# A change to a kernel

A Trainium2 kernel in raw Bass. Each change is traced through the code before it is run; then its result is given, and at the end why.

## The inputs

From the reference program:

~~~python
D_MODEL = 1024
BATCH = 1
SEQ = 256
DEPTH = 1
RET_HEADS = 8
RET_DK = 64
RET_DV = 128
DN_HEADS = 8
DN_DK = 128
DN_DV = 128
CHUNK = 128
SHORT_CONV = 4
FFN_CONV = 3
D_FF = 2816
ROPE_BASE = 10000.0
EPS = 1e-6
GN_EPS = 1e-5
RET_QK = RET_HEADS * RET_DK
RET_V = RET_HEADS * RET_DV
DN_QK = DN_HEADS * DN_DK
DN_V = DN_HEADS * DN_DV
SPLITS = (RET_QK, RET_QK, RET_V, RET_V, DN_QK, DN_QK, DN_V, DN_V, DN_HEADS, DN_HEADS, D_MODEL, D_MODEL)
D_IN = sum(SPLITS)
DN_CONV_CH = 2 * DN_QK + DN_V
DEPTH_2 = 2
N_META = 16
N_MIXERS = 2
EXPAND = 2
D_INNER = EXPAND * D_MODEL
RMS_EPS = 1e-6
N_RWKV_LAYERS = (DEPTH_2 + 1) // 2
N_MLA_LAYERS = DEPTH_2 // 2
RWKV_HEAD = 64
RWKV_HEADS = D_INNER // RWKV_HEAD
DECAY_LORA = 64
AAA_LORA = 64
RWKV_WIDTHS = (D_INNER, D_INNER, D_INNER, D_INNER, DECAY_LORA, AAA_LORA)
N_LERP = len(RWKV_WIDTHS)
RWKV_IN = sum(RWKV_WIDTHS)
GN_EPS_2 = 64e-5
MLA_HEADS = 16
QK_NOPE = 128
QK_ROPE = 64
V_HEAD = 128
Q_LORA = 512
KV_LORA = 256
Q_BLOCK = 128
def setup_inputs(seed=0):
    out = dict(first_inputs(seed))
    for name, value in second_inputs(seed + 1).items():
        if name != "x":
            out[name + "_2"] = value
    return out
def setup_inputs(seed=0):
    import zlib
    import numpy as np
    out = dict(_drawn_inputs(seed))
    spreads = {}
    factors = {'ffn_conv_b': 3.617,
     'rwkv_k_k_2': 3.21,
     'rwkv_ln_w_2': 2.977,
     'mla_q_norm_2': 5.043,
     'mla_kv_norm_2': 3.786,
     'rwkv_ln_b_2': 3.705}
    for name, (base, spread) in spreads.items():
        noise = np.random.default_rng([zlib.crc32(name.encode()), seed]).standard_normal(out[name].shape)
        drawn = base * np.exp(spread * noise) if base else spread * noise
        out[name] = __import__('jax').numpy.asarray(drawn.astype(out[name].dtype))
    for name, factor in factors.items():
        out[name] = (out[name] * factor).astype(out[name].dtype)
    return out
~~~

## The kernel

This version passes the check below. Parts that the changes do not touch are left out, as marked.

~~~python
from contextlib import ExitStack
import numpy as np
import concourse.bass as bass
from concourse import mybir
F32 = mybir.dt.float32
F32R = mybir.dt.float32r
ALU = mybir.AluOpType
ACT = mybir.ActivationFunctionType
AX_X = mybir.AxisListType.X
P = 128
D = 1024
DT = D // P
T1 = 256
META = 16
T2 = T1 + META
H1 = 8
CH = 128
DFF = 2816
FT = DFF // P
RH = 32
RN = 64
PAIRS = RH // 2
RCH = [(0, META), (META, CH), (META + CH, CH)]
# ... lines 24 to 26 left out
LEVELS = 7
# ... lines 28 to 36 left out
CB = 16
UB = 8
HALVES = 3
SLOTS = 6
# ... lines 41 to 45 left out
def weight_order():
# ... lines 47 to 50 left out
    def wide(w, k, off):
# ... lines 52 to 77 left out
    for h in range(AH):
        if h % 2 == 0:
            order += [("mla_w_q_up_2", k * P, [(h * 192 + 128, 64), (h * 192 + 320, 64)]) for k in range(4)]
        order += [("mla_w_q_up_2", k * P, [(h * 192, P)]) for k in range(4)]
        order += [("mla_w_kv_up_2", k * P, [(h * 256, P)]) for k in range(2)]
# ... lines 83 to 94 stand in the diff
    n = RW_AHEAD + sum(RW_OUTS) * p + sum(FILL[x] for x in names[:names.index(slot) + 1])
    return min(n, sum(RW_OUTS) * PAIRS)
# ... lines 97 to 101 left out
for _l in range(1, LEVELS):
# ... lines 103 to 119 left out
NVEC = _at
def constants():
# ... lines 122 to 127 left out
    half = (i // 64) == (j // 64)
# ... lines 129 to 140 left out
    for h in range(H1):
        sel[h, h] = 1
# ... lines 143 to 149 stand in the diff
    starts = [t for t, _ in RCH]
    out["reset"] = np.broadcast_to(~np.isin(np.arange(T2), starts) * 1.0, (P, T2))
    inv = (f(10000.0) ** (-np.arange(0, 64, 2, dtype=f) / f(64))).astype(f)
# ... lines 153 to 160 left out
    out["amask"] = m
    m = np.zeros((P, T2))
# ... lines 163 to 168 stand in the diff
    d = np.arange(T1)[None, :] - np.arange(P)[:, None]
    t = np.where(d >= 0, np.exp(lg[:, None, None] * np.maximum(d, 0)), 0) * 0.125
    return t.transpose(1, 0, 2).reshape(P, -1).astype(np.float32)
CONST = constants()
COFF, _at = {}, 0
for _name, _v in CONST.items():
# ... lines 175 to 181 stand in the diff
            return ctx.enter_context(nc.sbuf_tensor(name, shape, F32))
        sems = {}
        def S(name):
            if name not in sems:
                sems[name] = ctx.enter_context(nc.semaphore(name))
            return sems[name]
        loaded = [S(f"weights_loaded{i}") for i in range(SLOTS)]
        ring = sb("ring", [P, SLOTS * CB * P])
# ... lines 190 to 192 left out
        con = sb("con", [P, NCONST])
# ... lines 194 to 198 left out
        def part(name, shape, dtype=F32R):
# ... lines 200 to 219 left out
        taken = [0]
        def area(at, *dims):
            n = int(np.prod(dims))
            assert at + n <= ARENA, (at, n)
            v = arena[:, at:at + n]
            if len(dims) == 2:
                v = v.rearrange("p (a b) -> p a b", a=dims[0])
            elif len(dims) == 3:
                v = v.rearrange("p (a b c) -> p a b c", a=dims[0], b=dims[1])
            elif len(dims) == 4:
                v = v.rearrange("p (a b c d) -> p a b c d", a=dims[0], b=dims[1], c=dims[2])
            taken[0] = at + n
            return v
# ... lines 233 to 275 left out
        xs = area(0, 4, DT, T2)
        dx = area(8704, DT, T2)
# ... lines 278 to 286 stand in the diff
        ar = area(taken[0], 2, 2, T2)
        bk = area(taken[0], 2, T2)
        GG = area(taken[0], 2, 4, 4 * P)
        G0 = area(taken[0], 2, 2, 4 * META)
# ... lines 291 to 293 left out
        sqf = sq[:, :, :].rearrange("p a b -> p (a b)")
        uf = u[:, :, :].rearrange("p a b -> p (a b)")
# ... lines 296 to 312 stand in the diff
        ckvn = area(taken[0], 2, T2)
        kr = area(taken[0], 2, T2)
# ... lines 315 to 326 left out
        bank = [ctx.enter_context(nc.psum_tensor(f"bank{i}", [P, 512], F32)) for i in range(8)]
        def C(name, n=P, rows_=P):
            return con[0:rows_, COFF[name]:COFF[name] + n]
        def V(name, t, rows_=P):
# ... lines 331 to 342 stand in the diff
        block = ctx.enter_context(nc.Block())
        outputs = gemm_sizes()
# ... lines 345 to 369 left out
        def unit(i):
            at = unit_start[i] % (CB * SLOTS) * P
            hi, lo = (w_hi1, w_lo1) if i < first_units else (w_hi2, w_lo2) if i < ffn_end else (w_hi3, w_lo3)
            return ring[:, at:at + UB * P], hi[:, i % HALVES, :], lo[:, i % HALVES, :], unit_start[i] // CB
        def split_lo(engine, ops, i, signal):
            whole, hi, lo, c = unit(i)
# ... lines 376 to 379 left out
        def _(sp):
            sp.dma_start(h[:, :, META:], xT).then_inc(S("x_loaded"), 16)
            first = COFF["mean128"]
# ... lines 383 to 404 left out
        def _(pe):
# ... lines 406 to 408 left out
            def weights(width=1):
# ... lines 410 to 414 left out
                at = (b % (CB * SLOTS)) * P
# ... lines 416 to 430 left out
            def project_split(x_hi, x_lo, kt, signal=None, base=0, T=T1):
                b = free_bank()
                for k in range(kt):
# ... lines 434 to 440 left out
                    hi, lo = [x[:, j * P:(j + 1) * P] for x in unit(i)[1:3]]
# ... lines 442 to 530 left out
                ins = nc.tensor.matmul(bank[3][:, 8 * j:8 * j + 8], rows[0:8, r, c * CH:(c + 1) * CH], C("ident", 8, 8),
                                       start=True, stop=True)
# ... lines 533 to 562 left out
                    nc.tensor.transpose(bank[7][:, m * P:(m + 1) * P], conv[:, hd, t], C("ident"))
# ... lines 564 to 568 left out
                    ins = nc.tensor.transpose(bank[6][:, m * P:(m + 1) * P], conv[:, 16 + hd, t], C("ident"))
# ... lines 570 to 576 left out
                        ins = nc.tensor.transpose(bank[3][:, m * P:(m + 1) * P], Ud[:, m, :], C("ident"))
# ... lines 578 to 635 left out
            pe.wait_ge(S("lerped"), 1)
# ... lines 637 to 646 left out
            def fill(upto):
                while filled[0] < upto:
                    q, k = divmod(filled[0], sum(RW_OUTS))
                    j = 0
                    while k >= RW_OUTS[j]:
                        k -= RW_OUTS[j]
                        j += 1
                    if k == 0:
                        if q == 0 and j in (R_K, R_R):
                            pe.wait_ge(S("lerped"), 2 if j == R_K else 3)
                        if q == 0 and j in (R_V, R_G):
                            pe.wait_ge(S("lerped_pool"), 1 if j == R_V else 2)
                        if j == R_KK:
                            pe.wait_ge(S("rw_kk2"), q + 1)
                        if j == R_BONUS:
                            pe.wait_ge(S("rw_feats"), q + 1)
# ... lines 663 to 670 stand in the diff
                        x = xs[:, {R_K: 0, R_R: 1, R_V: 2, R_G: 3}[j], k, :]
                        ins = nc.tensor.matmul(b[:, 0:T2], weights(), x, start=k == 0, stop=k == DT - 1)
                    if k == RW_OUTS[j] - 1:
                        ins.then_inc(S("proj_done"), 1)
                    filled[0] += 1
            def grams(p, c):
# ... lines 677 to 688 stand in the diff
                    ins = nc.tensor.transpose(bank[b][0:n, j * P:(j + 1) * P], src[:, t0:t0 + n], C("ident"))
# ... lines 690 to 694 left out
            def chain_z(p, c):
                t0, n = RCH[c]
# ... lines 697 to 705 left out
                if c >= 1:
                    nc.tensor.matmul(bank[7][:, t], S0, ar[:, p % 2, 1, t], start=True, stop=False).then_inc(S("rw_s0_read"), 1)
# ... lines 708 to 716 stand in the diff
                t0, n = RCH[c]
                t = slice(t0, t0 + n)
# ... lines 719 to 728 left out
            def center(p):
                pe.wait_ge(S("rw_ys"), p + 1)
                nc.tensor.matmul(bank[5][:, 0:T2], C("center64"), ys, start=True, stop=True).then_inc(S("rw_centered"), 1)
            def variance(p):
                pe.wait_ge(S("rw_sq"), p + 1)
# ... lines 734 to 745 stand in the diff
                grams(p, 2)
                fill(fill_end(p, "grams"))
# ... lines 748 to 756 stand in the diff
                pe.wait_ge(S("rw_toks_taken"), 3 * p + 1)
                to_tokens(p, 0, 5)
# ... lines 759 to 794 stand in the diff
                    fill(fill_end(p, f"delta{l}"))
                if p >= 1:
                    center(p - 1)
            pe.wait_ge(S("rw_step"), 7 * PAIRS)
            variance(PAIRS - 2)
            pe.wait_ge(S("rw_pair_done"), PAIRS - 1)
# ... lines 801 to 806 left out
            pe.wait_ge(S("rw_pair_done"), PAIRS)
# ... lines 808 to 815 left out
            nc.tensor.matmul(bank[3][:, 0:T2], C("perm"), kr[:, 0, :], start=True, stop=True).then_inc(S("kr_swapped"), 1)
# ... lines 817 to 855 left out
                    ins = nc.tensor.transpose(o, src, C("ident", n, n))
# ... lines 857 to 889 left out
        def _(act):
            taken_n = [0]
            chain = [0]
            def link(ins):
                chain[0] += 1
                ins.then_inc(S("act_chain"), 1)
                act.wait_ge(S("act_chain"), chain[0])
# ... lines 897 to 916 left out
            def split_hi(upto):
                while split[0] < min(upto, len(unit_start)):
                    i = split[0]
                    split[0] += 1
                    whole, hi, _, c = unit(i)
# ... lines 922 to 1013 left out
            for g in range(4):
# ... lines 1015 to 1047 left out
                nc.scalar.activation(vn1, bank[4][:, 0:256], ACT.Copy).then_inc(S("dn_v1_taken"), 1)
# ... lines 1049 to 1060 left out
            for t in range(DT):
                act.wait_ge(S("u_tile"), DT + t + 1)
                nc.scalar.activation(u_hi[:, t, :], u[:, t, 0:T1], ACT.Copy).then_inc(S("u_hi_ready"), 1)
# ... lines 1064 to 1075 left out
                if m >= 1:
                    up_silu(m - 1)
# ... lines 1078 to 1095 stand in the diff
                elif j in (R_W, R_A):
                    i = j - R_W
                    take(gin[:, q % 2, i, :], ACT.Tanh, n=T2, bias=half_bias[:, i * PAIRS + q:i * PAIRS + q + 1], scale=0.5)
                elif j == R_KK:
                    if q >= 1:
                        act.wait_ge(S("rw_feats"), q)
# ... lines 1102 to 1108 left out
                else:
# ... lines 1110 to 1115 left out
                    nc.scalar.activation(gtanh, bank[i % 2][:, 0:T2], ACT.Tanh, scale=0.5).then_inc(S("proj_taken"), 1)
            def take_until(n):
                while took[0] < outs_at(n):
                    take_rwkv(*divmod(took[0], 8))
                    took[0] += 1
            def exponentials(q):
# ... lines 1122 to 1125 left out
                nc.scalar.activation(Wp, dd, ACT.Exp, scale=-DECAY_C).then_inc(S("rw_w"), 1)
            def chain_z(p, c):
                n = RCH[c][1]
                act.wait_ge(S("rw_z"), 3 * p + c + 1)
                nc.scalar.activation(Zs[0:n, :], bank[5][0:n, 0:P], ACT.Copy).then_inc(S("rw_z_taken"), 1)
            def chain_sa(p, c):
# ... lines 1132 to 1135 left out
                nc.scalar.activation(nSA[0:n, :], bank[6][0:n, 0:P], ACT.Copy).then_inc(S("rw_sa_taken"), 1)
            def take_ys(p):
# ... lines 1138 to 1140 left out
                nc.scalar.activation(ys, bank[7][:, 0:T2], ACT.Copy).then_inc(S("rw_ys"), 1)
# ... lines 1142 to 1146 left out
            def deviation(p):
                act.wait_ge(S("rw_var"), p + 1)
# ... lines 1149 to 1164 stand in the diff
                    if c == 0:
                        take_until(fill_end(p, "first"))
# ... lines 1167 to 1169 left out
                    nc.scalar.activation(tok[0:n, p % 2, c, 2, :], b[0:n, 256:384], ACT.Copy, scale=-1.0)\
                        .then_inc(S("rw_toks_taken"), 1)
# ... lines 1172 to 1186 stand in the diff
                    if l == 3 and p + 1 < PAIRS:
                        exponentials(p + 1)
# ... lines 1189 to 1201 left out
            act.wait_ge(S("rw_pair_done"), PAIRS)
# ... lines 1203 to 1275 left out
        def _(dve):
            chain = [0]
            V_ = nc.vector
            def link(ins):
                chain[0] += 1
                ins.then_inc(S("dve_chain"), 1)
                dve.wait_ge(S("dve_chain"), chain[0])
# ... lines 1283 to 1308 left out
            for s, first in enumerate((8, 0, 16)):
                ahead = 8 + 8 * (s + 1) + 2
# ... lines 1311 to 1475 left out
            V_.tensor_tensor(dx[:, :, 1:], u[:, :, 0:T2 - 1], u[:, :, 1:], ALU.subtract).then_inc(S("dx_ready"), 1)
# ... lines 1477 to 1479 left out
            for row, dst in ((4, xs_wa[:, 0]), (5, xs_wa[:, 1]), (1, xs[:, 0]), (0, xs[:, 1])):
# ... lines 1481 to 1483 left out
                if row != 4:
                    ins.then_inc(S("lerped"), 1)
            dve.wait_ge(S("lerped"), 3)
            dve.wait_ge(S("lerped_pool"), 2)
            p0 = n0 + 8 + 1
# ... lines 1489 to 1497 left out
            def chain_state(p, c):
                dve.wait_ge(S("rw_state"), 2 * p + c + 1)
                if c == 1:
                    link(V_.tensor_tensor(S0, S0, bank[5][:, 0:P], ALU.add))
                elif p >= 1:
# ... lines 1503 to 1547 stand in the diff
                    scale_norm(p - 2)
                for i, c in enumerate((1, 2, 0)):
                    n = RCH[c][1]
# ... lines 1551 to 1585 stand in the diff
                chain_state(PAIRS - 1, c)
            scale_norm(PAIRS - 1)
            finish(PAIRS - 1)
            n1 = p0 + 8 * PAIRS
            def post(layer):
# ... lines 1591 to 1594 left out
                for t in range(DT):
                    if t == 0:
                        dve.wait_ge(S("proj_taken"), (n1, n_all)[layer])
                    link(V_.scalar_tensor_tensor(out=mixed[:, t, :], in0=mixed[:, t, :], scalar=V("norm_post_2", 8 * layer + t),
                                                 in1=rs[:, :], op0=ALU.mult, op1=ALU.mult))
                    V_.tensor_tensor(h[:, t, :], h[:, t, :], mixed[:, t, :], ALU.add).then_inc(S("h_tile"), 1)
# ... lines 1601 to 1612 left out
            V_.tensor_tensor(kr[:, 1, :], kr[:, 1, :], kr[:, 0, :], ALU.add).then_inc(S("kr_ready"), 1)
# ... lines 1614 to 1672 left out
        def _(pool):
            for i in range(1, first_units, 2):
                split_lo(pool, nc.gpsimd, i, "w_lo_odd")
            for g in range(4):
                pool.wait_ge(S("dn_A"), g + 1)
                for l in range(LEVELS):
                    if l >= 2:
                        pool.wait_ge(S("dn_y"), 6 * g + l - 2) if l >= 3 else pool.wait_ge(S("dn_step"), 7 * g + 1)
                    nc.gpsimd.tensor_tensor(AMd[:, l % 2], ATd, over(levels[:, l, :], 4), ALU.mult).then_inc(S("dn_mask"), 1)
                    if l >= 1:
                        if l >= 3:
                            pool.wait_ge(S("dn_delta"), 6 * g + l - 2)
                        nc.gpsimd.memset(parts(Yd[l % 2], l, 1), 0.0).then_inc(S("dn_y_zero"), 1)
# ... lines 1686 to 1692 left out
                    nc.gpsimd.tensor_tensor(prod_lo[:, m - 1, :], prod[:, m - 1, :], prod_hi[:, m - 1, :].bitcast(F32), ALU.subtract)\
                        .then_inc(S("prod_split"), 1)
# ... lines 1695 to 1700 stand in the diff
                ins.then_inc(S("scaled_pool"), 1)
# ... lines 1702 to 1729 stand in the diff
def gemm_sizes():
    n = [DT] * 8 + [0, 4 * DT] * 2 + [DT] * 56 + [DT] * 24 + [DT] * (2 * FT) + [FT] * 8
    n += [DT]
    for p in range(PAIRS):
        n += [DT, 0, 0, DT, 0, DT, 0, DT]
    n += [IT] * 8 + [DT] * 7 + [0, 0, 8] * 4
    for hd in range(AH):
        n += ([4] if hd % 2 == 0 else []) + [4, 2, DT]
    return n + [IT] * 8
def kernel(**inputs):
# ... lines 1740 to 1744 left out
    for b, (w, r0, pieces) in enumerate(weight_order()):
        at = 0
# ... lines 1747 to 1749 left out
    vecs = np.zeros((P, NVEC), np.float32)
# ... lines 1751 to 1757 left out
    consts = np.concatenate([v.astype(np.float32) for v in CONST.values()], axis=1)
    arrays = {
# ... lines 1760 to 1763 left out
        "consts": consts,
# ... lines 1765 to 1770 stand in the diff
    args = [nc.dram_tensor(k, v.shape, F32, kind="ExternalInput").ap() for k, v in arrays.items()]
    out = nc.dram_tensor("outT", (P, DT, T1), F32, kind="ExternalOutput").ap()
# ... lines 1773 to 1776 left out
~~~

## The check

Each version is built for the chip and then run in the instruction-level simulator with its race detector on. The run must end, and the outputs must be finite and agree with the reference within bounds. A version can fail by a data race, a semaphore race, a deadlock, NaN or inf, wrong values, a read of memory that it has not written, or a refusal by the build. The simulator fills memory that was never written with NaN and refuses most reads of bytes that still belong to an earlier tile.

## Change 1, to the kernel above

~~~diff
--- before.py
+++ after.py
@@ -83,12 +83,12 @@
         order += outs("mla_w_in_2", MLA_G, [h], DT)
     order += outs("mla_w_out_2", 0, range(8), IT)
     return order
-R_K, R_W, R_A, R_R, R_KK, R_V, R_BONUS, R_G = range(8)
-RW_OUTS = (8, 1, 1, 8, 1, 8, 1, 8)
-RW_AHEAD = 8 + 1 + 1 + 1 + 8 + 3
-FILL = {"start1": 2, "start2": 3, "bonus": 1, "grams": 4, "gram0": 4, "first": 4}
+R_W, R_A, R_K, R_R, R_KK, R_V, R_BONUS, R_G = range(8)
+RW_OUTS = (1, 1, 8, 8, 1, 8, 1, 8)
+RW_AHEAD = 1 + 1 + 8 + 8 + 1 + 7
+FILL = {"start": 1, "bonus": 1, "grams": 4, "gram0": 4, "first": 4}
 for _l in range(1, LEVELS):
-    FILL.update({f"t{_l}": 2, f"y{_l}": 0, f"delta{_l}": 1})
+    FILL.update({f"y{_l}": 2, f"delta{_l}": 2 if _l <= 4 else 1})
 assert sum(FILL.values()) == sum(RW_OUTS), sum(FILL.values())
 def fill_end(p, slot):
     names = list(FILL)
@@ -143,7 +143,8 @@
     out["sel"] = sel.reshape(P, -1)
     for name, n in (("mask_rw", P), ("mask_rw0", META)):
         m = np.zeros((P, 4, n))
-        m[:n, 0] = m[:n, 2] = (i > j)[:n, :n]
+        m[:n, 0] = -1.0 * ((i == j + 1) & (i % 2 == 1))[:n, :n]
+        m[:n, 2] = (i > j)[:n, :n]
         m[:n, 3] = (i >= j)[:n, :n]
         m[:, 1] = -m[:, 3]
         out[name] = m.reshape(P, -1)
@@ -163,6 +164,13 @@
     m[:META, 256:] = np.where(j >= i, 0, neg)[:META, :META]
     out["amask2"] = m
     return out
+def pair_masks():
+    i, j = np.arange(P)[None, :], np.arange(P)[:, None]
+    same = (i // 64) == (j // 64)
+    out = [same & ((i % 64) >> l == (j % 64) >> l) for l in range(1, LEVELS)]
+    i = np.arange(META)[None, :]
+    out += [(i // 8 == j // 8) & ((i % 8) >> l == (j % 8) >> l) for l in range(1, 4)]
+    return np.concatenate(out, axis=1).astype(np.float32)
 def decay_table():
     g = 1.0 - 2.0 ** (-5.0 - np.arange(H1, dtype=np.float32))
     lg = np.log(g.astype(np.float64))
@@ -175,7 +183,7 @@
     COFF[_name] = _at
     _at += _v.shape[1]
 NCONST = _at
-def build(nc, xT, metaT, wstream, vecs, consts, decays, wdbda, wlora, outT):
+def build(nc, xT, metaT, wstream, vecs, consts, decays, wdbda, wlora, pmasks, outT):
     ctx = ExitStack()
     with ctx:
         def sb(name, shape):
@@ -278,9 +286,9 @@
         xs_wa = area(8704 + 2176, 2, DT, T2)
         yo = area(8704, PAIRS, T2)
         cs, dd, Wc, kk2, sdk, kp = [area(13056 + i * T2, T2) for i in range(6)]
-        Wi, Wp, tk, kkn = cs, dd, kk2, sdk
+        Wi, Wp, kkn = cs, dd, sdk
         bonv = area(14688, 3, T2)
-        lo = area(taken[0], T2)
+        lo = area(taken[0], 2, T2)
         gin = area(taken[0], 2, 5, T2)
         gate = area(taken[0], 3, T2)
         wl = area(taken[0], INNER)
@@ -296,17 +304,27 @@
         def four(flat, at):
             return flat[:, at:at + 4 * P].rearrange("p (a b) -> p a b", a=4)
         Ur = [four(uf, 0), four(uf, 512)]
-        Tr = uf[:, 1024:1280].rearrange("p (a b) -> p a b", a=4)
-        Yr = [four(uf, 1536), four(sqf, 0)]
-        AMr = [four(sqf, 512), four(sqf, 1024)]
+        Tr = uf[:, 1024:1280].rearrange("p (a b) -> p a b", a=2)
+        T0 = uf[:, 1280:1408]
+        W0 = uf[:, 1408:1424]
+        U0 = [uf[:, 1424 + 32 * i:1456 + 32 * i].rearrange("p (a b) -> p a b", a=2) for i in range(2)]
+        Wr = uf[:, 1536:1792].rearrange("p (a b) -> p a b", a=2)
+        A20p = uf[:, 1792:1952]
+        A20 = uf[:, 1952:1984].rearrange("p (a b) -> p a b", a=2)
+        Up = [sqf[:, 512 * i:512 * i + 512].rearrange("p (h g n) -> p h g n", h=2, g=4) for i in range(2)]
+        A2r = four(sqf, 1024)
         Zs, nSA = sqf[:, 1536:1664], sqf[:, 1664:1792]
         S0 = uf[:, 2048:2176]
         ys = sqf[:, 1792:1792 + T2]
         half_bias = sqf[:, 2064:2064 + 2 * PAIRS]
         gtanh = area(taken[0], T2)
-        T0, Y0, = [area(taken[0], 2, META) for _ in range(2)]
-        U0 = [area(taken[0], 2, META) for _ in range(2)]
-        AM0 = [area(taken[0], 2, META) for _ in range(2)]
+        levels = con[:, COFF["levels"]:COFF["levels"] + LEVELS * P].rearrange("p (l n) -> p l n", l=LEVELS)
+        pmask = levels[:, 1:, :]
+        pmask0 = area(taken[0], 3, META)
+        A2p = area(taken[0], 2, 4, 64)
+        U0w = area(taken[0], 2, 160)
+        U0p = [U0w[:, i, 0:2 * META].rearrange("p (h g n) -> p h g n", h=2, g=2) for i in range(2)]
+        tk = area(taken[0], T2)
         cq = area(0, 4, T2)
         ckv = area(taken[0], 2, T2)
         cqn = area(taken[0], 4, T2)
@@ -331,12 +349,19 @@
             return vec[0:rows_, VOFF[name] + t:VOFF[name] + t + 1]
         def eps_col(i):
             return con[:, COFF["eps"] + i:COFF["eps"] + i + 1]
-        levels = con[:, COFF["levels"]:COFF["levels"] + LEVELS * P].rearrange("p (l n) -> p l n", l=LEVELS)
         sel = con[:, COFF["sel"]:COFF["sel"] + H1 * P].rearrange("p (l n) -> p l n", l=H1)
         def parts(ap, l, odd):
             return ap.rearrange("p m (b e s) -> p m b e s", e=2, s=1 << l)[:, :, :, odd, :]
         def packed(ap, l):
             return ap.rearrange("p (m b s) -> p m b s", m=4, s=1 << l)
+        def after(ap, l, odd):
+            return ap.rearrange("p h g n -> p h (g n)").rearrange("p h (x e s) -> p x h e s", e=2, s=1 << l)[:, :, :, odd, :]
+        def halves(ap, l):
+            return ap.rearrange("p g n -> p (g n)").rearrange("p (x h s) -> p x h s", h=2, s=1 << l)
+        def first_halves(ap):
+            return ap.rearrange("p h g n -> p h (g n)").rearrange("p h (g x s) -> p g x h s", g=ap.shape[2], s=2)
+        def by_bit1(ap):
+            return ap.rearrange("p g (x h s) -> p g x h s", h=2, s=2)
         def over(ap, n):
             r, c = ap.shape
             return ap.unsqueeze(1).to_broadcast([r, n, c])
@@ -663,8 +688,7 @@
                         current[0] = free_bank()
                     b = current[0]
                     if j in (R_W, R_A):
-                        r = slice(64 * (j - R_W), 64 * (j - R_W) + 64)
-                        ins = nc.tensor.matmul(b[:, 0:T2], wl[r, q * P:(q + 1) * P], lo[r, :], start=True, stop=True)
+                        ins = nc.tensor.matmul(b[:, 0:T2], wl[:, q * P:(q + 1) * P], lo[:, j - R_W, :], start=True, stop=True)
                     elif j in (R_KK, R_BONUS):
                         ins = nc.tensor.matmul(b[:, 0:T2], C("ones64"), kk2 if j == R_KK else tk, start=True, stop=True)
                     else:
@@ -677,12 +701,22 @@
                 t0, n = RCH[c]
                 t = slice(t0, t0 + n)
                 banks = ((5, 6), (2, 3), (4, 7))[c]
+                at = 256 if c == 0 else 0
                 for i in range(2):
                     for j in range(2):
                         r = slice(64 * j, 64 * j + 64)
-                        ins = nc.tensor.matmul(bank[banks[j]][0:n, i * 2 * n:(i + 1) * 2 * n], bk[r, i, t], ar[r, p % 2, :, t],
+                        ins = nc.tensor.matmul(bank[banks[j]][:, at + i * 2 * n:at + (i + 1) * 2 * n], bk[r, i, t0:t0 + P],
+                                               ar[r, p % 2, :, t], start=True, stop=True)
+                ins.then_inc(S("rw_grams"), 1)
+            def turned_grams(p):
+                for c in (1, 2, 0):
+                    t0, n = RCH[c]
+                    at = (320, 0, P)[c]
+                    for j in range(2):
+                        r = slice(64 * j, 64 * j + 64)
+                        ins = nc.tensor.matmul(bank[5 + j][:, at:at + n], ar[r, p % 2, 0, t0:t0 + P], bk[r, 0, t0:t0 + n],
                                                start=True, stop=True)
-                ins.then_inc(S("rw_grams"), 1)
+                ins.then_inc(S("rw_turned"), 1)
             def to_tokens(p, c, b):
                 t0, n = RCH[c]
                 for j, src in enumerate((gin[:, p % 2, 4, :], bk[:, 1, :], bk[:, 0, :])):
@@ -708,9 +742,10 @@
             def chain_sa(p, c):
                 n = RCH[c][1]
                 pe.wait_ge(S("rw_z_taken"), 3 * p + c + 1)
+                pe.wait_ge(S("rw_even"), 6 * p + 6)
                 for j in range(2):
                     f = slice(64 * j, 64 * j + 64)
-                    inv = U0[p % 2][0:n, j, :] if c == 0 else Ur[p % 2][:, 2 * (c - 1) + j, :]
+                    inv = U0[p % 2][0:n, j, 0:n] if c == 0 else Ur[p % 2][:, 2 * (c - 1) + j, :]
                     ins = nc.tensor.matmul(bank[6][0:n, f], inv, Zs[0:n, f], start=True, stop=True)
                 ins.then_inc(S("rw_sa"), 1)
             def chain_y(p, c):
@@ -734,12 +769,12 @@
                 nc.tensor.matmul(bank[6][:, 0:T2], C("mean64"), sqr, start=True, stop=True).then_inc(S("rw_var"), 1)
             pe.wait_ge(S("proj_taken"), pn[0])
             pe.wait_ge(S("wl_loaded"), 16)
+            pe.wait_ge(S("rw_zeroed"), 3)
             fill(RW_AHEAD)
             for p in range(PAIRS):
-                fill(fill_end(p, "start1"))
+                fill(fill_end(p, "start"))
                 if p >= 2:
                     variance(p - 2)
-                fill(fill_end(p, "start2"))
                 fill(fill_end(p, "bonus"))
                 pe.wait_ge(S("rw_feats"), p + 1)
                 grams(p, 1)
@@ -748,9 +783,10 @@
                 if p >= 2:
                     pe.wait_ge(S("rw_normed"), p - 1)
                 grams(p, 0)
+                turned_grams(p)
                 fill(fill_end(p, "gram0"))
-                am, U, Y = AMr, Ur[p % 2], Yr
                 pe.wait_ge(S("rw_grams_taken"), 3 * p + 3)
+                pe.wait_ge(S("rw_turned_taken"), p + 1)
                 to_tokens(p, 1, 5)
                 to_tokens(p, 2, 6)
                 fill(fill_end(p, "first"))
@@ -759,36 +795,34 @@
                 for l in range(1, LEVELS):
                     short = l < 4
                     pe.wait_ge(S("rw_step"), 7 * p + l)
-                    for m in range(4):
-                        ins = nc.tensor.transpose(bank[3][:, m * P:(m + 1) * P], U[:, m, :], C("ident"))
+                    if l >= 2:
+                        pe.wait_ge(S("rw_even"), 6 * p + l - 1)
+                    U, small = Up[l % 2], U0p[l % 2]
+                    for g in range(2):
+                        ins = nc.tensor.transpose(bank[3][:, g * P:(g + 1) * P], U[:, 0, 2 * g:2 * g + 2, :].rearrange("p a b -> p (a b)"),
+                                                  C("ident"))
                     if short:
-                        for j in range(2):
-                            ins = nc.tensor.transpose(bank[2][0:META, 320 + j * META:320 + (j + 1) * META], U0[p % 2][0:META, j, :],
-                                                      C("ident", META, META))
+                        ins = nc.tensor.transpose(bank[3][:, 2 * P:3 * P], U0w[:, l % 2, 0:P], C("ident"))
                     ins.then_inc(S("rw_t"), 1)
-                    fill(fill_end(p, f"t{l}"))
-                    pe.wait_ge(S("rw_mask"), 7 * p + l + 1)
-                    pe.wait_ge(S("rw_t_taken"), 6 * p + l)
-                    for m in range(4):
-                        ins = nc.tensor.matmul(bank[2][:, m * 64:(m + 1) * 64], am[l % 2][:, m, :], Tr[:, m, :], start=True, stop=True)
+                    pe.wait_ge(S("rw_packed"), 6 * p + l)
+                    for g in range(2):
+                        ins = nc.tensor.matmul(bank[2][:, g * P:(g + 1) * P], A2p[:, l % 2, 2 * g:2 * g + 2, :].rearrange("p a b -> p (a b)"),
+                                               U[:, 1, 2 * g:2 * g + 2, :], start=True, stop=True)
                     if short:
-                        for j in range(2):
-                            ins = nc.tensor.matmul(bank[2][0:META, 256 + j * META:256 + (j + 1) * META], AM0[l % 2][0:META, j, :],
-                                                   T0[0:META, j, :], start=True, stop=True)
+                        ins = nc.tensor.matmul(bank[2][:, 2 * P:2 * P + META], A20p[:, META * (l - 1):META * (l - 1) + P], small[:, 1],
+                                               start=True, stop=True)
                     ins.then_inc(S("rw_y"), 1)
                     if l == 1:
                         pe.wait_ge(S("rw_toks_taken"), 3 * p + 3)
                     if p >= 1:
                         (chain_z, chain_y)[(l - 1) % 2](p - 1, (l - 1) // 2)
                     fill(fill_end(p, f"y{l}"))
+                    pe.wait_ge(S("rw_t_taken"), 6 * p + l)
                     pe.wait_ge(S("rw_y_taken"), 6 * p + l)
-                    for m in range(4):
-                        ins = nc.tensor.matmul(bank[4][:, m * 64:(m + 1) * 64], Y[l % 2][:, m, :],
-                                               parts(U[:, m:m + 1, :], l, 1)[:, 0], start=True, stop=True)
+                    for g in range(2):
+                        ins = nc.tensor.matmul(bank[4][:, g * P:(g + 1) * P], Tr[:, g, :], Wr[:, g, :], start=True, stop=True)
                     if short:
-                        for j in range(2):
-                            ins = nc.tensor.matmul(bank[4][0:META, 256 + j * META:256 + (j + 1) * META], Y0[0:META, j, :],
-                                                   U0[p % 2][0:META, j, :], start=True, stop=True)
+                        ins = nc.tensor.matmul(bank[4][:, 2 * P:2 * P + META], T0, W0, start=True, stop=True)
                     ins.then_inc(S("rw_delta"), 1)
                     if p >= 1 and l % 2 == 1:
                         chain_sa(p - 1, (l - 1) // 2)
@@ -1078,18 +1112,24 @@
             up_silu(FT - 1)
             take_for_sum(down, DT)
             act.dma_start(wl, wlora).then_inc(S("wl_loaded"), 16)
+            wide = (LEVELS - 1) * P
+            act.dma_start(pmask, pmasks[:, 0:wide].rearrange("p (a b) -> p a b", a=LEVELS - 1)).then_inc(S("pmask_loaded"), 16)
+            act.dma_start(pmask0, pmasks[:, wide:].rearrange("p (a b) -> p a b", a=3)).then_inc(S("pmask_loaded"), 16)
             norm_of_h(2 * DT, T2)
             act.wait_ge(S("proj_done"), taken_n[0] + 1)
             i = taken_n[0]
             taken_n[0] += 1
-            nc.scalar.activation(lo[0:64, :], bank[i % 2][0:64, 0:T2], ACT.Tanh)
-            nc.scalar.activation(lo[64:128, :], bank[i % 2][64:128, 0:T2], ACT.Copy).then_inc(S("proj_taken"), 1)
+            act.wait_ge(S("lo_zeroed"), 2)
+            nc.scalar.activation(lo[0:64, 0, :], bank[i % 2][0:64, 0:T2], ACT.Tanh)
+            nc.scalar.activation(lo[64:128, 1, :], bank[i % 2][64:128, 0:T2], ACT.Copy).then_inc(S("proj_taken"), 1)
             took = [0]
             def take_rwkv(q, j):
+                if j == R_W and q >= 2:
+                    act.wait_ge(S("rw_feats"), q - 1)
+                if j == R_V and q >= 2:
+                    act.wait_ge(S("rw_toks_taken"), 3 * q - 3)
+                    act.wait_ge(S("rw_bonus_taken"), q - 1)
                 if j == R_K:
-                    if q >= 2:
-                        act.wait_ge(S("rw_toks_taken"), 3 * q - 3)
-                        act.wait_ge(S("rw_bonus_taken"), q - 1)
                     take(gin[:, q % 2, 2, :], n=T2)
                     act.wait_ge(S("proj_taken"), taken_n[0])
                     nc.scalar.activation(kk2, gin[:, q % 2, 2, :], ACT.Square, scale=V("rwkv_k_k_2", q)).then_inc(S("rw_kk2"), 1)
@@ -1149,16 +1189,43 @@
                 if p >= 1:
                     act.wait_ge(S("rw_pair_done"), p)
                 nc.scalar.activation(sdn, bank[6][:, 0:T2], ACT.Sqrt, bias=eps_col(2)).then_inc(S("rw_sd"), 1)
+            def pack(p, l):
+                nc.scalar.activation(A2p[:, l % 2].rearrange("p m (b s) -> p m b s", s=1 << l), parts(A2r, l, 0), ACT.Copy)\
+                    .then_inc(S("rw_packed"), 1)
+            def keep_even(p, l):
+                if l == 3:
+                    nc.scalar.activation(U0[p % 2][0:META, :, 0:8], U0p[l % 2][0:META, 0], ACT.Copy)
+                elif l < 3:
+                    nc.scalar.activation(after(U0p[(l + 1) % 2][0:META], l, 0), halves(U0p[l % 2][0:META, 0], l), ACT.Copy)
+                if l == LEVELS - 1:
+                    ins = nc.scalar.activation(Ur[p % 2][:, :, 0:64], Up[l % 2][:, 0], ACT.Copy)
+                else:
+                    ins = nc.scalar.activation(after(Up[(l + 1) % 2], l, 0), halves(Up[l % 2][:, 0], l), ACT.Copy)
+                ins.then_inc(S("rw_even"), 1)
             act.wait_ge(S("half_bias_ready"), 1)
-            take_until(10)
+            act.wait_ge(S("rw_zeroed"), 3)
+            take_until(2)
             exponentials(0)
             take_until(RW_AHEAD)
             for p in range(PAIRS):
                 if p >= 2:
                     square(p - 2)
-                take_until(fill_end(p, "start1"))
+                take_until(fill_end(p, "start"))
                 if p >= 2:
                     deviation(p - 2)
+                take_until(fill_end(p, "grams"))
+                act.wait_ge(S("rw_turned"), p + 1)
+                if p >= 1:
+                    act.wait_ge(S("rw_delta"), 6 * p)
+                for j in range(2):
+                    nc.scalar.activation(A20[0:META, j, :], bank[5 + j][0:META, 320:320 + META], ACT.Copy)
+                    ins = nc.scalar.activation(A2r[:, j::2, :], bank[5 + j][:, 0:2 * P].rearrange("p (a b) -> p a b", a=2), ACT.Copy)
+                ins.then_inc(S("rw_turned_taken"), 1)
+                for l in range(1, 4):
+                    nc.scalar.activation(A20p[0:META, META * (l - 1):META * l].rearrange("p (m b s) -> p m b s", m=2, s=1 << l),
+                                         parts(A20[0:META], l, 0), ACT.Copy)
+                act.wait_ge(S("rw_turned_taken"), p + 1)
+                pack(p, 1)
                 take_until(fill_end(p, "gram0"))
                 for i, c in enumerate((1, 2, 0)):
                     n = RCH[c][1]
@@ -1172,15 +1239,12 @@
                 for l in range(1, LEVELS):
                     act.wait_ge(S("rw_t"), 6 * p + l)
                     if l < 4:
-                        nc.scalar.activation(T0[0:META].rearrange("p a b -> p (a b)"), bank[2][0:META, 320:352], ACT.Copy)
-                    nc.scalar.activation(packed(Tr.rearrange("p a b -> p (a b)"), l), parts(bank[3][:, :].rearrange("p (a b) -> p a b", a=4), l, 0),
-                                         ACT.Copy).then_inc(S("rw_t_taken"), 1)
-                    take_until(fill_end(p, f"t{l}"))
-                    act.wait_ge(S("rw_y"), 6 * p + l)
-                    act.wait_ge(S("rw_y_zero"), 6 * p + l)
-                    if l < 4:
-                        nc.scalar.activation(Y0[0:META].rearrange("p a b -> p (a b)"), bank[2][0:META, 256:288], ACT.Copy)
-                    nc.scalar.activation(parts(Yr[l % 2], l, 0), packed(bank[2][:, 0:256], l), ACT.Copy).then_inc(S("rw_y_taken"), 1)
+                        nc.scalar.activation(T0[:, 0:META], bank[3][:, 2 * P:2 * P + META], ACT.Copy)
+                    nc.scalar.activation(Tr, bank[3][:, 0:2 * P].rearrange("p (a b) -> p a b", a=2), ACT.Copy)\
+                        .then_inc(S("rw_t_taken"), 1)
+                    keep_even(p, l)
+                    if l + 1 < LEVELS:
+                        pack(p, l + 1)
                     if p >= 1 and l % 2 == 1:
                         chain_z(p - 1, (l - 1) // 2)
                     take_until(fill_end(p, f"y{l}"))
@@ -1503,45 +1567,55 @@
                     dve.wait_ge(S("rw_s0_read"), 2 * p)
                 V_.scalar_tensor_tensor(out=S0, in0=S0 if c else bank[5][:, 0:P], scalar=fcol[:, p % 3, c:c + 1], in1=C("ones64"),
                                         op0=ALU.mult, op1=ALU.mult).then_inc(S("rw_state_taken"), 1)
-            def feats_decay(q):
+            def feats_sums(q):
                 sg = gin[:, q % 2, 0, :]
                 dve.wait_ge(S("proj_taken"), p0 + 8 * q + R_A + 1)
                 link(V_.tensor_scalar(gin[:, q % 2, 0:2, :], gin[:, q % 2, 0:2, :], 0.5, 0.5, ALU.mult, ALU.add))
                 link(V_.tensor_tensor_scan(cs, C("reset", T2), sg, 0.0, ALU.mult, ALU.add))
+            def feats_middle(q):
                 link(V_.tensor_copy(mids, cs[:, META + 63:META + 63 + CH + 1:CH]))
                 long_cs = cs[:, META:].rearrange("p (c t) -> p c t", c=2)
                 link(V_.tensor_tensor(long_cs, long_cs, mids.unsqueeze(2).to_broadcast([P, 2, CH]), ALU.subtract))
+            def feats_decay(q):
+                sg = gin[:, q % 2, 0, :]
                 V_.tensor_tensor(fcol[:, q % 3], cs[:, META - 1:META + CH:CH], mids, ALU.add)
                 V_.tensor_tensor(dd, cs, sg, ALU.subtract).then_inc(S("rw_cs"), 1)
+            def feats_gain(q):
+                link(V_.tensor_scalar(kp, gin[:, q % 2, 1, :], 1.0, V("rwkv_k_a_2", q), ALU.subtract, ALU.mult))
             def feats_key(q):
-                a, k = gin[:, q % 2, 1, :], gin[:, q % 2, 2, :]
-                link(V_.tensor_scalar(kp, a, 1.0, V("rwkv_k_a_2", q), ALU.subtract, ALU.mult))
-                link(V_.scalar_tensor_tensor(out=kp, in0=kp, scalar=1.0, in1=k, op0=ALU.add, op1=ALU.mult))
+                dve.wait_ge(S("proj_taken"), p0 + 8 * q + R_K + 1)
+                link(V_.scalar_tensor_tensor(out=kp, in0=kp, scalar=1.0, in1=gin[:, q % 2, 2, :], op0=ALU.add, op1=ALU.mult))
             def feats_decayed_key(q):
                 if q >= 1:
                     dve.wait_ge(S("rw_toks"), 3 * q)
                 dve.wait_ge(S("rw_w"), q + 1)
                 V_.tensor_tensor(bk[:, 1, :], kp, Wi, ALU.mult)
-            def feats_norm(q):
-                dve.wait_ge(S("proj_taken"), p0 + 8 * q + R_KK + 1)
-                link(V_.tensor_scalar(kkn, sdk, 1e-12, None, ALU.max))
-                link(V_.reciprocal(kkn, kkn))
-            def feats_products(q):
+            def feats_bonus(q):
+                dve.wait_ge(S("proj_taken"), p0 + 8 * q + R_R + 1)
+                V_.scalar_tensor_tensor(out=tk, in0=gin[:, q % 2, 3, :], scalar=V("rwkv_r_k_2", q), in1=kp, op0=ALU.mult, op1=ALU.mult)
+            def feats_norm(q, half):
+                t = slice(half * T2 // 2, (half + 1) * T2 // 2)
+                if half == 0:
+                    dve.wait_ge(S("proj_taken"), p0 + 8 * q + R_KK + 1)
+                    link(V_.tensor_scalar(kkn, sdk, 1e-12, None, ALU.max))
+                link(V_.reciprocal(kkn[:, t], kkn[:, t]))
+            def feats_unit(q):
                 a, k = gin[:, q % 2, 1, :], gin[:, q % 2, 2, :]
                 link(V_.scalar_tensor_tensor(out=kkn, in0=k, scalar=V("rwkv_k_k_2", q), in1=kkn, op0=ALU.mult, op1=ALU.mult))
                 link(V_.tensor_tensor(bk[:, 0, :], kkn, a, ALU.mult))
+            def feats_last(q):
                 V_.tensor_tensor(bk[:, 0, :], bk[:, 0, :], Wi, ALU.mult)
                 if q >= 2:
                     dve.wait_ge(S("rw_s0_read"), 2 * (q - 1))
                 V_.tensor_tensor(ar[:, q % 2, 0, :], kkn, Wp, ALU.mult)
-            def feats_last(q):
-                feats_products(q)
-                r = gin[:, q % 2, 3, :]
-                dve.wait_ge(S("proj_taken"), p0 + 8 * q + R_R + 1)
-                V_.scalar_tensor_tensor(out=tk, in0=r, scalar=V("rwkv_r_k_2", q), in1=kp, op0=ALU.mult, op1=ALU.mult)
-                V_.tensor_tensor(ar[:, q % 2, 1, :], r, Wc, ALU.mult).then_inc(S("rw_feats"), 1)
-            for part in (feats_decay, feats_key, feats_decayed_key, feats_norm, feats_last):
+                V_.tensor_tensor(ar[:, q % 2, 1, :], gin[:, q % 2, 3, :], Wc, ALU.mult).then_inc(S("rw_feats"), 1)
+            for part in (feats_sums, feats_middle, feats_decay, feats_gain, feats_key, feats_decayed_key, feats_bonus):
                 part(0)
+            feats_norm(0, 0)
+            feats_norm(0, 1)
+            feats_unit(0)
+            feats_last(0)
+            dve.wait_ge(S("pmask_loaded"), 32)
             for p in range(PAIRS):
                 if p >= 2:
                     dve.wait_ge(S("rw_yc"), 3 * (p - 1))
@@ -1551,35 +1625,70 @@
                     dve.wait_ge(S("rw_grams"), 3 * p + i + 1)
                     for j in range(2):
                         if c == 0:
-                            ins = V_.tensor_tensor(G0[0:n, p % 2, j, :], bank[5 + j][0:n, 0:4 * n], C("mask_rw0", 4 * n, n), ALU.mult)
+                            ins = V_.tensor_tensor(G0[0:n, p % 2, j, :], bank[5 + j][0:n, 256:256 + 4 * n], C("mask_rw0", 4 * n, n), ALU.mult)
                         else:
                             b = ((2, 3), (4, 7))[c - 1][j]
                             ins = V_.tensor_tensor(GG[:, p % 2, 2 * (c - 1) + j, :], bank[b][:, :], C("mask_rw", 4 * P), ALU.mult)
                     ins.then_inc(S("rw_grams_taken"), 1)
+                    if c == 2:
+                        dve.wait_ge(S("rw_grams_taken"), 3 * p + 2)
+                        V_.tensor_tensor(first_halves(Up[1]), by_bit1(GG[:, p % 2, :, 0:P]), by_bit1(over(C("ident"), 4)), ALU.add)
+                dve.wait_ge(S("rw_grams_taken"), 3 * p + 3)
+                V_.tensor_tensor(first_halves(U0p[1][0:META]), by_bit1(G0[0:META, p % 2, :, 0:META]),
+                                 by_bit1(over(C("ident", META, META), 2)), ALU.add)\
+                  .then_inc(S("rw_step"), 1)
                 if p >= 2:
                     finish(p - 2)
                 dve.wait_ge(S("proj_taken"), p0 + 8 * p + R_BONUS + 1)
                 V_.tensor_tensor(bonv[:, p % 3, :], bonv[:, p % 3, :], gin[:, p % 2, 4, :], ALU.mult).then_inc(S("rw_bonus_taken"), 1)
-                U = Ur[p % 2]
-                dve.wait_ge(S("rw_mask"), 7 * p + 1)
-                V_.tensor_tensor(U0[p % 2][0:META], over(C("ident", META, META), 2), AM0[0][0:META], ALU.subtract)
-                V_.tensor_tensor(U, over(C("ident"), 4), AMr[0], ALU.subtract).then_inc(S("rw_step"), 1)
-                dve.wait_ge(S("rw_step"), 7 * p + 1)
                 for l in range(1, LEVELS):
-                    dve.wait_ge(S("rw_delta"), 6 * p + l)
+                    dve.wait_ge(S("rw_y"), 6 * p + l)
                     if l < 4:
-                        M = U0[p % 2][0:META]
-                        V_.tensor_tensor(M, M, bank[4][0:META, 256:256 + 2 * META].rearrange("p (a b) -> p a b", a=2), ALU.subtract)
-                    V_.tensor_tensor(parts(U, l, 1), parts(U, l, 1), packed(bank[4][:, 0:256], l), ALU.subtract).then_inc(S("rw_step"), 1)
-                    if p >= 1 and l in (2, 4):
-                        chain_state(p - 1, l // 2 - 1)
+                        V_.tensor_tensor(W0, bank[2][:, 2 * P:2 * P + META], pmask0[:, l - 1, :], ALU.mult)
+                    V_.tensor_tensor(Wr, bank[2][:, 0:2 * P].rearrange("p (a b) -> p a b", a=2), over(pmask[:, l - 1, :], 2), ALU.mult)\
+                      .then_inc(S("rw_y_taken"), 1)
+                    ahead = p + 1 < PAIRS
                     if l == 1:
                         dve.wait_ge(S("proj_taken"), p0 + 8 * p + R_G + 1)
                         V_.scalar_tensor_tensor(out=gate[:, p % 3, :], in0=gtanh, scalar=1.0, in1=gate[:, p % 3, :],
                                                 op0=ALU.add, op1=ALU.mult).then_inc(S("rw_gated"), 1)
-                    elif p + 1 < PAIRS:
-                        (feats_decay, feats_key, feats_decayed_key, feats_norm, feats_last)[l - 2](p + 1)
-                    dve.wait_ge(S("rw_step"), 7 * p + 1 + l)
+                    elif ahead and l == 2:
+                        feats_middle(p + 1)
+                    elif ahead and l == 3:
+                        feats_gain(p + 1)
+                    elif ahead and l == 4:
+                        feats_decayed_key(p + 1)
+                    elif ahead and l == 5:
+                        feats_norm(p + 1, 0)
+                    elif ahead:
+                        feats_unit(p + 1)
+                    dve.wait_ge(S("rw_delta"), 6 * p + l)
+                    if l < 4:
+                        odd, delta = U0p[l % 2][0:META, 1], bank[4][0:META, 2 * P:2 * P + META].rearrange("p (g n) -> p g n", g=2)
+                        if l == 3:
+                            V_.tensor_tensor(U0[p % 2][0:META, :, 8:], odd, delta, ALU.subtract)
+                        else:
+                            V_.tensor_tensor(after(U0p[(l + 1) % 2][0:META], l, 1), halves(odd, l), halves(delta, l), ALU.subtract)
+                    odd, delta = Up[l % 2][:, 1], bank[4][:, 0:2 * P].rearrange("p (g n) -> p g n", g=4)
+                    if l == LEVELS - 1:
+                        ins = V_.tensor_tensor(Ur[p % 2][:, :, 64:], odd, delta, ALU.subtract)
+                    else:
+                        ins = V_.tensor_tensor(after(Up[(l + 1) % 2], l, 1), halves(odd, l), halves(delta, l), ALU.subtract)
+                    ins.then_inc(S("rw_step"), 1)
+                    if p >= 1 and l in (2, 4):
+                        chain_state(p - 1, l // 2 - 1)
+                    if ahead and l == 1:
+                        feats_sums(p + 1)
+                    elif ahead and l == 2:
+                        feats_decay(p + 1)
+                    elif ahead and l == 3:
+                        feats_key(p + 1)
+                    elif ahead and l == 4:
+                        feats_bonus(p + 1)
+                    elif ahead and l == 5:
+                        feats_norm(p + 1, 1)
+                    elif ahead:
+                        feats_last(p + 1)
             scale_norm(PAIRS - 2)
             finish(PAIRS - 2)
             for c in range(2):
@@ -1695,6 +1804,10 @@
             for i in range(first_units + 2 * FT + 3, ffn_end, 2):
                 split_lo(pool, nc.gpsimd, i, "w_lo_odd")
             pool.wait_ge(S("dx_ready"), 1)
+            nc.gpsimd.memset(lo[64:128, 0, :], 0.0).then_inc(S("lo_zeroed"), 1)
+            pool.wait_ge(S("lo_zeroed"), 1)
+            nc.gpsimd.memset(lo[0:64, 1, :], 0.0).then_inc(S("lo_zeroed"), 1)
+            pool.wait_ge(S("lo_zeroed"), 2)
             for row, dst in ((2, xs[:, 2]), (3, xs[:, 3])):
                 for t in range(DT):
                     ins = nc.gpsimd.tensor_scalar(dst[:, t, :], dx[:, t, :], V("rwkv_mu_2", row * 8 + t), None, ALU.mult)
@@ -1702,28 +1815,13 @@
                 pool.wait_ge(S("scaled_pool"), row - 1)
                 nc.gpsimd.tensor_tensor(dst, dst, u[:, :, :], ALU.add).then_inc(S("lerped_pool"), 1)
             pool.wait_ge(S("lerped_pool"), 2)
-            for p in range(PAIRS):
-                pool.wait_ge(S("rw_grams_taken"), 3 * p + 2)
-                if p >= 1:
-                    pool.wait_ge(S("rw_y"), 6 * p)
-                for l in range(LEVELS):
-                    if l == 2:
-                        pool.wait_ge(S("rw_step"), 7 * p + 1)
-                    if l >= 3:
-                        pool.wait_ge(S("rw_y"), 6 * p + l - 2)
-                    if l == 0:
-                        nc.gpsimd.tensor_tensor(AMr[0], GG[:, p % 2, :, 0:P], over(levels[:, 0, :], 4), ALU.mult)
-                        pool.wait_ge(S("rw_grams_taken"), 3 * p + 3)
-                    if l < 4:
-                        ins = nc.gpsimd.tensor_tensor(AM0[l % 2][0:META], G0[0:META, p % 2, :, 0:META],
-                                                over(levels[0:META, l, 0:META], 2), ALU.mult)
-                    if l >= 1:
-                        ins = nc.gpsimd.tensor_tensor(AMr[l % 2], GG[:, p % 2, :, 0:P], over(levels[:, l, :], 4), ALU.mult)
-                    ins.then_inc(S("rw_mask"), 1)
-                    if l >= 1:
-                        if l >= 3:
-                            pool.wait_ge(S("rw_delta"), 6 * p + l - 2)
-                        nc.gpsimd.memset(parts(Yr[l % 2], l, 1), 0.0).then_inc(S("rw_y_zero"), 1)
+            pool.wait_ge(S("lerped"), 3)
+            nc.gpsimd.memset(U0w, 0.0).then_inc(S("rw_zeroed"), 1)
+            pool.wait_ge(S("rw_zeroed"), 1)
+            nc.gpsimd.memset(A20p, 0.0).then_inc(S("rw_zeroed"), 1)
+            pool.wait_ge(S("rw_zeroed"), 2)
+            nc.gpsimd.memset(T0, 0.0).then_inc(S("rw_zeroed"), 1)
+            pool.wait_ge(S("rw_zeroed"), 3)
             for i in range(ffn_end + 1, len(unit_start), 2):
                 split_lo(pool, nc.gpsimd, i, "w_lo_odd")
 DN_SCALE = 128 ** -0.5
@@ -1765,6 +1863,7 @@
         "decays": decay_table(),
         "wdbda": two["w_in"][:, O_DB:O_DB + 16].reshape(DT, P, 16).transpose(1, 0, 2).reshape(P, DT * 16),
         "wlora": np.concatenate([a["rwkv_w2_2"][0], a["rwkv_a2_2"][0]], axis=0),
+        "pmasks": pair_masks(),
     }
     arrays = {k: np.ascontiguousarray(v) for k, v in arrays.items()}
     nc = _bacc.Bacc("TRN2", target_bir_lowering=False, num_devices=1, dynamic_dma_scratch_size=1024)
~~~

### Trace

1. Hunks in order.
   - Output order becomes R_W, R_A, R_K, R_R, …; `RW_OUTS`, `RW_AHEAD`, `FILL` follow.
   - `mask_rw` part 0 becomes a negated pair superdiagonal; `pair_masks` and argument `pmasks` are new.
   - `lo` gains a second half; `Tr`, `T0`, `W0`, `U0`, `Wr`, `A20p`, `A20` go to `uf`; `Up`, `A2r` go to `sqf`; `pmask0`, `A2p`, `U0w`, `tk` go to the arena; `pmask` lies over `levels`.
   - PE: W/A matmuls over 128 rows, c=0 grams at column 256 of banks 5/6, `turned_grams` into banks 5/6, level loop on banks 3, 2, 4.
   - ACT: mask DMAs, `pack`, `keep_even`, A20/A2r evacuation.
   - DVE: feature parts resplit; inverse kept as even/odd halves.
   - Pool: mask work removed, zeroing memsets added.

2. Fill counts. `RW_OUTS` sums to 1+1+8+8+1+8+1+8 = 36. `FILL` is 1+1+4+4+4 = 14, plus y1..y6 = 12, plus deltas 4·2+2·1 = 10, which gives 36; the assert holds. `RW_AHEAD` = 26 puts W, A, K, R, KK and seven of V's eight matmuls ahead, and "start" adds the eighth. This closes.

3. Layouts. `uf` has 2176 columns: Ur 0–1024, Tr to 1280, T0 to 1408, W0 to 1424, U0 to 1488, Wr 1536–1792, A20p to 1952, A20 to 1984, S0 from 2048. In `sqf`: Up to 1024, A2r to 1536, Zs/nSA to 1792, ys to 2064. No overlap. Arena growth is 272+48+512+320+272−192 = 1232 words, 4928 bytes; `ARENA` is left out, so the total cannot be formed.

4. Level algebra. Up[1] splits columns by bit 1: `first_halves` and `by_bit1` both give g, x, h, s with 4·32·2·2 = 512. At l, `after` puts bit l inside and bit l+1 as the half; `halves` reads old columns with that bit as h. For l=5, s=32, x=4 and the products match. At l=6 the halves land in `Ur[..., 0:64]` and `64:`. For META, h=2, g=2, n=8 uses 32 columns; l=3 writes 0:8 and 8:. `pmask` keeps the 64-column halves apart and pairs equal blocks, so cross products between the two heads of a pair vanish. The result is the inverse.

5. Unwritten memory? `U0w`, `A20p`, `T0` are zeroed by Pool in full; PE and ACT wait `rw_zeroed` 3, and DVE's first `U0p` write follows `rw_grams` from PE. `A20p[:, 32:160]` at l=3 fits 160 columns. `lo` is zeroed before ACT's `act.wait_ge(S("lo_zeroed"), 2)`. These close.

6. Up reuse between engines. At l, ACT writes `Up[(l+1)%2]` after `rw_t` 6p+l; PE reached that after `rw_step` 7p+l and `rw_even` 6p+l−1, so level l−1's readers are finished. DVE's new Up[1] for pair p follows grams of pair p, which PE issued after level 6 of p−1, where `rw_even` 6(p−1)+5 was waited. `pack(p, 1)` follows `rw_delta` 6p. `chain_sa` waits `rw_even` 6p+6 for the argument p. Ordered.

7. Is `A20` ordered on ACT? The lines are `nc.scalar.activation(A20[0:META, j, :], bank[5 + j]...)` and A2r for j=0,1, with `ins.then_inc(S("rw_turned_taken"), 1)`. Then `nc.scalar.activation(A20p[0:META, ...], parts(A20[0:META], l, 0), ACT.Copy)` runs three times, and only afterwards `act.wait_ge(S("rw_turned_taken"), p + 1)`. The wait guards `pack`, which reads A2r, but stands behind the reads of A20. Elsewhere ACT waits on itself before such a read: `act.wait_ge(S("proj_taken"), taken_n[0])` before the Square of `gin`, and `link`. For p=0 the j=1 write of A20 has one instruction between it and the first A20p read, and no wait. The Trainium skill (VectorE page) states that issue order does not make a same-engine read-after-write safe, naming a ScalarE accumulator case as well; it also says that one intervening DVE op removed the measured staleness, so the bytes may be right while the accesses remain unordered. This is a read-after-write race in every pair.

8. Banks 5 and 6. `grams(p, 0)` ends with `ins.then_inc(S("rw_grams"), 1)`, and `turned_grams(p)` follows with no wait, writing columns 0:256 and 320:336 of `bank[5 + j]`. DVE, released by `dve.wait_ge(S("rw_grams"), 3 * p + i + 1)` at i=2, reads columns 256:320 of the same banks. ACT, released by `rw_turned`, reads columns 0:256 without waiting for DVE's read. The bytes are disjoint, but the Trainium skill (PSUM page) says that two engines on one bank and quadrant collide even at disjoint columns, reads against reads included. Nothing orders these; whether they meet in time depends on the schedule, DVE having the c=1 and c=2 masks first.

9. Weight accounting. The unchanged `gemm_sizes` has per pair `n += [DT, 0, 0, DT, 0, DT, 0, DT]`, matching the old order with R_K first. The new order needs zeros at 0 and 1 and DT at 2. Blocks before pair 0: 64+64+448+192+352+176+8 = 1304, so R_K's eight blocks end at 1312 = 82·16, the end of a 16-block chunk, and each later pair adds 32. By this table the chunk is finished at output R_W, though PE reads its last weights at R_K, two outputs later. If the slot is released by that table, a refill DMA may overwrite `ring` under PE's reads. The lines that consume `outputs` are left out, so this is a strong possibility, of the same kind.

10. Remaining places. `pmask` overwrites `levels` by DMA after the down projection, past the first layer's use; DVE waits `pmask_loaded` 32, both DMAs in full. `tk` no longer shares `kk2`, and its reader PE waits `rw_feats`. Removed Pool signals `rw_mask` and `rw_y_zero` lose their waits too. No deadlock appears: `pack(p, l+1)` needs only `rw_t`, and `rw_y` needs only `rw_packed` and earlier steps.

11. Weighing. The arithmetic and handshakes hold. The unguarded A20 read is certain in program text on every pair; the shared banks 5/6 and the stale size table point to further unordered accesses, the latter possibly met sooner. All are data races, so the forecast is that the race detector stops this version.

Verdict before the run: it fails with a data race (chance of passing: 12 in 100).

### Result

The version failed with a data race.

~~~text
RaceCondition: Single-core race (core 0)
READ(ring) without proper synchronization with prior op WRITE(ring) that updates weights_loaded3 to 240, but this READ only waited on weights_loaded3 >= 224. The prior op is SDMA packets on HWDGE queue of SP (qSPDynamicHW) engines 0,1,2,3,4,5,6,7,8,9,10,11,12,13,14,15 (#93 on engine 0).
Prior Instruction I-281 :  SP DMACopy wait:S[proj_done]>=146 out=[dt.float32@ring_set+6144:[[12288, 128], [1, 2048]]] in=[dt.float32@wstream_set+22806528:[[2048, 128], [1, 2048]]] queue=qSPDynamicHW mode=Copy oob_is_err=True cce_op=AluOpType.bypass single_packet=False ant_dge_precooked=True  update:S[weights_loaded3]+=16
Current Instruction I-4467 :  PE Matmult wait:S[proj_taken]>=146 out=[dt.float32@bank1_set:[[512, 128], [1, 272]]] in=[dt.float32@arena_set:[[31860, 128], [1, 272]], dt.float32@ring_set+7168:[[12288, 128], [1, 128]]] start_tensor_calc=True stop_tensor_calc=False tile_size=(128, 128) tile_position=(0, 0) 
~~~

## Trying a fix

Step 9 found this. I-281's ring+6144 and 240 are chunk 87 refilling slot 3; its proj_done 146 is R_W of pair 0. I-4467 reads ring+7168, block 1304, R_K's first, in chunk 81 under count 224. `gemm_sizes` must follow the new `RW_OUTS`.

~~~diff
--- before.py
+++ after.py
@@ -1830,5 +1830,5 @@
     n += [DT]
     for p in range(PAIRS):
-        n += [DT, 0, 0, DT, 0, DT, 0, DT]
+        n += [0, 0, DT, DT, 0, DT, 0, DT]
     n += [IT] * 8 + [DT] * 7 + [0, 0, 8] * 4
     for hd in range(AH):
~~~

With zeros for R_W and R_A, block 1304 and its seven followers are charged to R_K, output 148, so the refill of slot 3 waits until PE has read them. Each pair keeps 32 blocks and eight outputs, so totals and later entries stay. The later release leaves five slots loaded, so a deadlock is unlikely. The A20 read of step 7 and the shared banks of step 8 run after this point and may now show. Chance of passing: 66 in 100.

The patched version failed with a data race.

~~~text
PsumBankConflict: PSUM bank conflict (core 0): DVE READ(bank5) and the earlier PE WRITE(bank5) both use PSUM bank 5, partitions 0-31, and nothing orders them: the earlier instruction is PE instruction #3571 and engine DVE is only synchronized with PE instructions through #3566. Two engines may not access one 2048-byte PSUM bank within the same 32-partition quadrant at the same time, reads included and whether or not their bytes overlap (here partitions 0-127 on PE and 0-15 on DVE): the bank is one single-ported RAM per partition and the hardware does not arbitrate. On trn2 the NEFF runs to completion and NRT reports TRAINIUM_NC_ERROR_TYPE_PSUM_COLLISION (NRT_EXEC_COMPLETED_WITH_ERR, code 1004), a colliding read can return corrupted data and a colliding Activation or DVE write is mostly dropped; measured for every pairing of a PE write, an Activation read or write and a DVE read or write in one block, clean across quadrants and across banks. Order the two with a semaphore wait, or put them on different banks. (neuron-cc's scheduler fences such pairs, in a pass concourse does not run; 
~~~

### A second try, on top of the first

The ring fault is gone; a fault it hid, step 8's, shows. DVE's c=0 mask reads bank5, partitions 0-15. Its wait on `rw_grams` reaches PE #3566, the last matmul of `grams(p, 0)`. The change's `turned_grams(p)` follows with six: #3567, #3569 and #3571 write bank 5, the others bank 6. The message is cut after that pair. ACT's reads of columns 0:256 and 320:336 are equally unordered with DVE's. DVE must wait for `rw_turned`, then ACT for `rw_grams_taken` 3p+3; PE already waits for both before `to_tokens`. A wait in PE alone would leave the two readers unordered. In the same ACT block the wait on `rw_turned_taken` moves above the A20p copies, as step 7 asks.

~~~diff
--- before.py
+++ after.py
@@ -1216,4 +1216,5 @@
                 take_until(fill_end(p, "grams"))
                 act.wait_ge(S("rw_turned"), p + 1)
+                act.wait_ge(S("rw_grams_taken"), 3 * p + 3)
                 if p >= 1:
                     act.wait_ge(S("rw_delta"), 6 * p)
@@ -1222,8 +1223,8 @@
                     ins = nc.scalar.activation(A2r[:, j::2, :], bank[5 + j][:, 0:2 * P].rearrange("p (a b) -> p a b", a=2), ACT.Copy)
                 ins.then_inc(S("rw_turned_taken"), 1)
+                act.wait_ge(S("rw_turned_taken"), p + 1)
                 for l in range(1, 4):
                     nc.scalar.activation(A20p[0:META, META * (l - 1):META * l].rearrange("p (m b s) -> p m b s", m=2, s=1 << l),
                                          parts(A20[0:META], l, 0), ACT.Copy)
-                act.wait_ge(S("rw_turned_taken"), p + 1)
                 pack(p, 1)
                 take_until(fill_end(p, "gram0"))
@@ -1624,4 +1625,6 @@
                     n = RCH[c][1]
                     dve.wait_ge(S("rw_grams"), 3 * p + i + 1)
+                    if c == 0:
+                        dve.wait_ge(S("rw_turned"), p + 1)
                     for j in range(2):
                         if c == 0:
~~~

Banks 5 and 6 now pass from PE to DVE to ACT and back to PE. PE sends `rw_turned` before the gram0 fill, and in the printed lines DVE's masks need nothing that ACT sends after its new wait, so no cycle appears. Each next increment follows the wait it could disturb. The risk is a further hidden conflict in the level loop, whose banks 2, 3 and 4 look ordered by their taken signals, or in left-out lines. Chance of passing: 77 in 100.

The patched version passed the check.

The run confirms the three waits and the size table together, in the simulator; the patched version was not run on a chip. It cures both faults and gives up the overlap of DVE's c=0 mask with the turned grams and ACT's copies. The moved `rw_turned_taken` wait was not tested alone. "A wait in PE alone would leave the two readers unordered" is false: PE waiting for `rw_grams_taken` 3p+3 before `turned_grams(p)` would order both.

## Why change 1 failed

Two rules decide the case. A ring read must be ordered before the DMA that refills its slot, and two engines must be ordered on one PSUM bank and quadrant even at disjoint bytes; both come from the checker's messages, the second also from the Trainium skill (PSUM page). Before the change R_K came first, as the table said, and no `turned_grams` followed `rw_grams`. On a chip PE could, by the code's order, have read weights of chunk 87 in place of those of chunk 81; this was not run.

The trace in hindsight. The forecast was right, but the last step put another cause, the `A20` read, first as certain. The first run reported the pair of step 9, there only "a strong possibility"; that step rested on left-out lines for the slot release, which the message settles, since the refill waits for `proj_done`. Step 8 then decided the second run: it named the missing order on banks 5 and 6 and left only the meeting in time open. Steps 8 and 9 hold. Step 7's read was reported by neither failing run, and the patched version mends it with the rest, so what the checker would say of it alone is not known.

To carry over. When a change reorders the outputs that consume a streamed weight ring, recount every table that tells the refill which output finishes a chunk, even one the diff leaves untouched. When it adds writes to a PSUM bank and quadrant after the signal that another engine's reader there waits for, order that reader against them, whatever the columns.
